# A change to a kernel

A Trainium2 kernel in raw Bass. Each change is traced through the code before it is run; then its result is given, and at the end why.

## The inputs

From the reference program:

~~~python
D_MODEL = 1024
BATCH = 1
SEQ = 512
DEPTH = 1
CHUNK = 128
N_SGU_GROUPS = 8
SGU_WIDTH = D_MODEL
SGU_GROUP_DIM = SGU_WIDTH // N_SGU_GROUPS
N_HEADS = 8
HEAD_DIM = 128
ATTN_WIDTH = N_HEADS * HEAD_DIM
Q_BLOCK = 128
D_FF = -(-8 * D_MODEL // (3 * 256)) * 256
EPS = 1e-6
_IN_SIZES = (SGU_WIDTH, SGU_WIDTH, ATTN_WIDTH, ATTN_WIDTH, ATTN_WIDTH, D_MODEL, D_MODEL, N_HEADS)
IN_WIDTH = sum(_IN_SIZES)
IN_SPLITS = tuple(int(s) for s in np.cumsum(_IN_SIZES)[:-1])
SC_WIDTH = D_MODEL // 4
SC_GROUPS = 4
SC_KERNEL = 3
SB_HEAD_DIM = 64
SB_HEADS = (D_MODEL // 4) // SB_HEAD_DIM
SB_WIDTH = SB_HEADS * SB_HEAD_DIM
SB_BLOCK = 128
SSM_INNER = D_MODEL // 2
SSM_HEAD_DIM = 64
SSM_HEADS = SSM_INNER // SSM_HEAD_DIM
SSM_GROUPS = 2
SSM_STATE = 64
SSM_CONV = 4
SSM_CHUNK = 256
SSM_CONV_DIM = SSM_INNER + 2 * SSM_GROUPS * SSM_STATE
N_BRANCH = 3
FFN_HIDDEN = -(-8 * D_MODEL // (3 * 256)) * 256
NORM_EPS = 1e-6
N_MOD = 6
IN_PROJ = sum(PROJ_SIZES)
def setup_inputs(seed=0):
    out = dict(first_inputs(seed))
    for name, value in second_inputs(seed + 1).items():
        if name != "x":
            out[name + "_2"] = value
    return out
def setup_inputs(seed=0):
    import zlib
    import numpy as np
    out = dict(_drawn_inputs(seed))
    spreads = {}
    factors = {'g_post_mix_2': 3.342,
     'g_pre_ffn_2': 2.841,
     'g_post_ffn_2': 3.59,
     'ssm_conv_b_2': 8.0,
     'ssm_a_log_2': 4.113,
     'ssm_d_2': 7.059,
     'ssm_norm_w_2': 8.0}
    for name, (base, spread) in spreads.items():
        noise = np.random.default_rng([zlib.crc32(name.encode()), seed]).standard_normal(out[name].shape)
        drawn = base * np.exp(spread * noise) if base else spread * noise
        out[name] = __import__('jax').numpy.asarray(drawn.astype(out[name].dtype))
    for name, factor in factors.items():
        out[name] = (out[name] * factor).astype(out[name].dtype)
    return out
~~~

## The kernel

This version passes the check below. Parts that the changes do not touch are left out, as marked.

~~~python
from contextlib import ExitStack
import numpy as np
import concourse.bass as bass
from concourse import mybir
F32 = mybir.dt.float32
F32R = mybir.dt.float32r
ALU = mybir.AluOpType
ACT = mybir.ActivationFunctionType
AX_X = mybir.AxisListType.X
P = 128
TOK = 512
NT = TOK // P
D = 1024
KD = D // P
FF = 2816
KF = FF // P
HEADS = 8
# ... lines 18 to 23 left out
SSM_HD = 64
CONV_K, SHORT_K = 4, 3
PAD = CONV_K
# ... lines 27 to 56 left out
UNITS, FIRST = lay_out_stream()
# ... lines 58 to 62 left out
STILL = Pace()
# ... lines 64 to 72 left out
def build(nc, a, out):
    with ExitStack() as ctx:
        base = 16512
        def at(name, kb, shape, dt=F32):
            return nc.alloc_sbuf_tensor_at(name, shape, dt, offset=base + int(kb * KB))
# ... lines 78 to 88 left out
        A = 96
# ... lines 90 to 109 left out
        act_hi = at("act_hi", A + 0, [P, KF, TOK], F32R)
        act_lo = at("act_lo", A + 44, [P, KF, TOK], F32R)
# ... lines 112 to 114 left out
        sc_lo = at("sc_lo", A + 12, [P, 2, TOK], F32R)
        ssm_hi = at("ssm_hi", A + 16, [P, 4, TOK], F32R)
# ... lines 117 to 123 stand in the diff
        sp_lo = at("sp_lo", A + 40, [P, 1280], F32R)
        conv_tmp = at("conv_tmp", A + 13, [P, TOK])
# ... lines 126 to 136 stand in the diff
        m2_lo = at("m2_lo", A + 56, [P, KD, TOK], F32R)
        sig = at("sig", A + 72, [P, 6, TOK])
        m2_tmp = at("m2_tmp", A + 84, [P, 2, TOK])
        M = 184
        ident_r = at("ident", M, [P, P], F32R)
        ident = ident_r[:].bitcast(F32)
        ones = at("ones", M + 0.5, [P, P])
        mask_qk = at("mask_qk", M + 1, [P, P], F32R)
        mask_st = at("mask_st", M + 1.5, [P, P], F32R)
# ... lines 146 to 151 left out
        mod_acc = at("mod_acc", M + 8.5, [P, 2, 512])
# ... lines 153 to 168 left out
        gain_4 = small("gain_4", KD)
        sgu_g = small("sgu_g", KD)
        bias_f = small("bias_f", 1)
        bias_dt = small("bias_dt", 1)
# ... lines 173 to 176 left out
        shift_col = [small(f"shift{n}", KD) for n in (1, 2)]
# ... lines 178 to 180 left out
        d_col = small("d_col", 4)
# ... lines 182 to 198 left out
        nacs_col = small("nacs_col", NT * HEADS)
        assert base + places[0] * KB <= 229344, places
        bank = ctx.enter_context(nc.psum_tensor("bank", [P, 8, 512], F32))
        def sems(*names):
            return [sem(n) for n in names]
# ... lines 204 to 210 left out
        x_again, wf_split = sems("x_again", "wf_split")
        x_loaded = sems(*(f"x_loaded{t}" for t in range(NT)))
        y_squared, x_squared, y_root, x_root, ln_root = sems("y_squared", "x_squared", "y_root", "x_root", "ln_root")
        xn_a_ready, xn_b_ready, tr_ready = sems("xn_a_ready", "xn_b_ready", "tr_ready")
        h_hi_done, h_lo_done, stats_done, var_ready = sems("h_hi_done", "h_lo_done", "stats_done", "var_ready")
        gain_in, x_added, stored, sq_shifted = sems("gain_in", "x_added", "stored", "sq_shifted")
        c_ready, mod_zero, mod_b_in, mod_summed = sems("c_ready", "mod_zero", "mod_b_in", "mod_summed")
        mod_w_in = sems("mod_w_in0", "mod_w_in1")
        mod_read, mod_out = sems("mod_read", "mod_out")
        row_mm, row_lin, row_ln, row_ready, rows_turned, cols_ready = sems(
            "row_mm", "row_lin", "row_ln", "row_ready", "rows_turned", "cols_ready")
        rows_split = sem("rows_split")
        score_ready, max_ready, prob_ready, prob_scaled = sems("score_ready", "max_ready", "prob_ready", "prob_scaled")
        pt_ready, pt_copied, pv_done, head_out, gated_b = sems("pt_ready", "pt_copied", "pv_done", "head_out", "gated_b")
        wsp_tr, wsp_done, v_normed, sgu_ready = sems("wsp_tr", "wsp_done", "v_normed", "sgu_ready")
        merged, merged_hi, merged_lo = sems("merged", "merged_hi", "merged_lo")
        act_hi_done, act_lo_done = sems("act_hi_done", "act_lo_done")
        pads_zero, conv_even, conv_odd, silu_x, z_silu = sems("pads_zero", "conv_even", "conv_odd", "silu_x", "z_silu")
# ... lines 229 to 236 stand in the diff
        m2_ready, m2_hi_done, m2_lo_done = sems("m2_ready", "m2_hi_done", "m2_lo_done")
        def wait(eng, s, value):
            if not isinstance(value, int) or value > 0:
                eng.wait_ge(s, value)
        def wait_used(eng, n, pace=STILL):
            if n < 0:
                assert pace is STILL
                return
            kind, value = UNITS[n]["used"]
            if kind == "full":
                wait(eng, acc_full, value + pace.by(4 * pace.rounds))
            else:
                wait(eng, mid_used, value + pace.by(pace.mids))
        def wait_full(eng, n, b, pace=STILL):
            wait(eng, acc_full, UNITS[n]["full"] + b + 1 + pace.by(4 * pace.rounds))
        def wait_emptied(eng, n, b, pace=STILL):
            u = UNITS[n]
            wait(eng, emptied[2 * u["half"] + b], u["round"] + 1 + pace.by(pace.rounds))
        def ktiles(t, k, width):
            return t[:, :].rearrange("p (k c) -> p k c", c=width)[:, 0:k, :]
        class Chain:
            def __init__(self, eng, s):
                self.eng, self.sem, self.count, self.turn, self.each = eng, s, 0, None, 0
            def then(self, ins):
                self.count += 1
                ins.then_inc(self.sem, 1)
                self.wait()
            def wait(self):
                v = self.count if self.turn is None else self.count + self.turn * self.each
                self.eng.wait_ge(self.sem, v)
# ... lines 267 to 272 left out
        n_out, n_up, n_dn = FIRST["out"], FIRST["up"], FIRST["down"]
        n_qk2, n_v2, n_x, n_z, n_sc = (FIRST[s] for s in ("sbqk", "sbv", "xbc", "z", "sc"))
        n_mg, n_out2, n_up2, n_dn2 = FIRST["merge"], FIRST["out2"], FIRST["up2"], FIRST["down2"]
        WIDTH = [TOK - P * j for j in range(NT)]
        START = [sum(WIDTH[:j]) for j in range(NT)]
        ATT_TASKS = [(h, i) for h in range(HEADS) for i in range(NT)]
        SB_TASKS = [(h, j) for h in range(SB_HEADS) for j in reversed(range(NT))]
        SSD_TASKS = [(h, j) for h in range(HEADS) for j in range(NT)]
# ... lines 281 to 445 left out
        def _(gp):
# ... lines 447 to 485 left out
            def mod_pair(pair):
                for which, chunk in enumerate(MOD_PAIRS[pair]):
                    m, col = 2 * pair + which, 512 * chunk
                    acc = mod_acc[:, which, :]
                    wait(gp, mod_read, pair)
                    gp.memset(acc, 0.0).then_inc(mod_zero, 1)
                    gp.wait_ge(mod_zero, m + 1)
                    gp.dma_start(mod_acc[0:1, which, :], a["mod_b_2"][:, col:col + 512]).then_inc(mod_b_in, 16)
                    for k in range(KD):
                        s, step = k % 2, KD * m + k
                        for ahead in ([0, 1] if k == 0 else [k + 1] if k + 1 < KD else []):
                            gp.dma_start(mod_raw[:, ahead % 2, :], mod_w[ahead, :, col:col + 512]).then_inc(mod_w_in[ahead % 2], 16)
                        gp.wait_ge(mod_w_in[s], 16 * (step // 2 + 1))
                        then(gp.tensor_scalar(mod_raw[:, s, :], mod_raw[:, s, :], c_silu[:, k:k + 1], None, ALU.mult))
                        if k == 0:
                            gp.wait_ge(mod_b_in, 16 * (m + 1))
                        ins = gp.tensor_tensor(acc, acc, mod_raw[:, s, :], ALU.add)
                        if k + 1 < KD:
                            then(ins)
                        else:
                            ins.then_inc(mod_summed, 1)
                            gp.wait_ge(mod_summed, m + 1)
# ... lines 508 to 515 left out
            for t in range(NT):
                gp.wait_ge(var_ready, t + 1)
                var = mean_var[:, 2 * t + 1:2 * t + 2]
                then(gp.tensor_scalar(var, var, EPS, None, ALU.add))
                gp.tensor_tensor(inv_rms[:, t:t + 1], var, power[:], ALU.pow).then_inc(ln_root, 1)
# ... lines 521 to 526 stand in the diff
                wait_emptied(gp, n_x + c // 2, 1)
                for k in reversed(range(CONV_K)):
                    o = PAD - (CONV_K - 1) + k
                    x, w = xbc_raw[:, c, o:o + TOK], conv_w[:, 6 * k + c:6 * k + c + 1]
                    if k == CONV_K - 1:
                        then(gp.tensor_scalar(xs_t[:, c, :], x, w, conv_b[:, c:c + 1], ALU.mult, ALU.add))
                        continue
                    then(gp.tensor_scalar(conv_tmp[:], x, w, None, ALU.mult))
                    ins = gp.tensor_tensor(xs_t[:, c, :], xs_t[:, c, :], conv_tmp[:], ALU.add)
                    if k > 0:
                        then(ins)
# ... lines 538 to 547 stand in the diff
            post_norm(2)
            mod_pair(5)
        @block.scalar
        def _(act):
            then = Chain(act, act_chain).then
            def split(n, pace=STILL, part=None):
                if n >= len(UNITS):
                    return
                u = UNITS[n]
                s, size = u["slot"], 512 * u["kt"]
                wait(act, raw_in[s], u["raw"] + pace.by(pace.raw[s]))
                wait_used(act, n - 2, pace)
                cols = slice(0, size) if part is None else slice(size // 2 * part, size // 2 * (part + 1))
                ins = act.copy(w_hi[s][:, cols], raw[s][:, cols])
                if part != 0:
                    ins.then_inc(hi_done, 1)
# ... lines 564 to 570 left out
            def hi_part(c, gain, shift, k, g):
# ... lines 572 to 574 left out
                scale, src, dst = gain[:, k:k + 1], turned(k, g), h_hi[:, k, token_half(g)]
# ... lines 576 to 584 left out
            def post_norm(k, n0, units, xn, gain, shift):
# ... lines 586 to 597 left out
                for what, t in steps(ACT_LAST if k == 3 else ACT_STEPS):
                    if what == "q":
                        square_bank(1, t)
                    elif what == "e":
                        act.wait_ge(y_squared, 8 * k + NT + t + 1)
                        act.wait_ge(sq_shifted, 1)
                        act.activation(rms_y[:, t:t + 1], sq_y[:, NT + t:NT + t + 1], ACT.Sqrt,
                                       bias=sq_y[:, t:t + 1]).then_inc(y_root, 1)
# ... lines 606 to 626 left out
            def take(n, b, dst, pace=STILL, func=ACT.Copy, scale=1.0):
                wait_full(act, n, b, pace)
                act.activation(dst, bank[:, 2 * UNITS[n]["half"] + b, :], func, scale=scale).then_inc(
                    emptied[2 * UNITS[n]["half"] + b], 1)
# ... lines 631 to 683 left out
            with act.Fori(0, 2) as i:
                pace = pair_pace(i)
                for j in range(2):
                    split(n_k + j + 1, pace)
                    dst = k_t[:, bass.ds(4 * i + 2 * j, 1), :]
# ... lines 689 to 734 left out
            for s in range(len(SB_TASKS) + 1):
# ... lines 736 to 747 left out
                if s > 0:
                    w = WIDTH[SB_TASKS[s - 1][1]]
                    act.wait_ge(e_ready, s)
                    wait(act, av_done, s - 2)
                    act.activation(att[:, (s - 1) % 2, 0:w], bank[:, 4 + (s - 1) % 2, 0:w], ACT.Exp).then_inc(att_ready, 1)
# ... lines 753 to 758 left out
            for hp in range(2):
                act.wait_ge(av_done, 8 * (hp + 1))
                act.copy(sb_hi[:, hp, :], bank[:, 6 + hp, :]).then_inc(sb_hi_done, 1)
            act.preload_act_table(ACT.Silu)
            for c in range(6):
                act.wait_ge(conv_odd if c % 2 else conv_even, c // 2 + 1)
                act.activation(xs_t[:, c, :], xs_t[:, c, :], ACT.Silu).then_inc(silu_x, 1)
            for c in range(4):
                wait_emptied(act, n_z + c // 2, c % 2)
# ... lines 768 to 789 stand in the diff
                for f in range(2):
                    take(n, f, sig[:, 2 * g + f, :], pace, ACT.Sigmoid)
            def merged_hi_parts(pair, p, pace):
                for f in range(2):
                    act.wait_ge(m2_ready, 2 * pair + f + 1 + pace.by(2))
                    act.copy(m2_hi[:, bass.ds(2 * p + (2 * pair + f), 1), :].rearrange("p a n -> p (a n)"),
                             m2_tmp[:, f, :]).then_inc(m2_hi_done, 1)
            split(n_mg + 1)
            gate_pair(n_mg, 0, STILL)
            for c in range(2):
                act.wait_ge(short_done, c + 1)
                act.copy(sc_hi[:, c, :], sc_raw[:, 4 + c, PAD:PAD + TOK]).then_inc(sc_hi_done, 1)
# ... lines 802 to 804 left out
            for c in range(4):
                act.wait_ge(y_normed, c + 1)
                act.copy(ssm_hi[:, c, :], y_ssm[:, c, :]).then_inc(ssm_hi_done, 1)
# ... lines 808 to 821 left out
        def _(dve):
            chain = Chain(dve, dve_chain)
            then = chain.then
            def split(n, pace=STILL, part=None):
                if n >= len(UNITS):
                    return
                u = UNITS[n]
                s, size = u["slot"], 512 * u["kt"]
                wait(dve, hi_done, n + 1 + pace.by(pace.units))
                cols = slice(0, size) if part is None else slice(size // 2 * part, size // 2 * (part + 1))
                ins = dve.tensor_tensor(w_lo[s][:, cols], raw[s][:, cols], w_hi[s][:, cols].bitcast(F32), ALU.subtract)
                if part != 0:
                    ins.then_inc(lo_done, 1)
            def take(n, b, dst, pace=STILL):
                wait_full(dve, n, b, pace)
                dve.tensor_copy(dst, bank[:, 2 * UNITS[n]["half"] + b, :]).then_inc(emptied[2 * UNITS[n]["half"] + b], 1)
# ... lines 838 to 842 left out
            def lo_part(c, gain, shift, k, g):
                src, hi, lo = turned(k, g), h_hi[:, k, token_half(g)].bitcast(F32), h_lo[:, k, token_half(g)]
# ... lines 845 to 864 left out
            def post_norm(k, n0, units, old, xn, gain, shift):
# ... lines 866 to 870 left out
                wait(dve, gain_in, 16 * k)
                for j in range(units):
                    split(n0 + j + 1)
                    if k >= 2 and j == 0:
                        mod_gate(k + 2, k, 4 if k == 2 else 6)
# ... lines 876 to 881 stand in the diff
                    split(n0 + units + j + 1)
                for what, t in steps(DVE_LAST if k == 3 else DVE_STEPS):
                    if what == "m":
                        gain_bank(1, t)
                    elif what == "x":
# ... lines 887 to 895 left out
                        for half in range(2):
                            was = strips(old[:, t, HALVES[half]]) if k == 0 else x_part(t, half)
                            dve.scalar_tensor_tensor(x_part(t, half), y_part(k, t, half), inv_rms[:, t:t + 1], was,
                                                     ALU.mult, ALU.add).then_inc(x_added, 1)
# ... lines 900 to 925 left out
            def hidden(n0, which):
                def tile(n, m_hi, m_lo, j, pace):
                    wait_emptied(dve, n, 0, pace)
                    wait_full(dve, n, 1, pace)
                    wait(dve, lo_done, n + 2 + pace.by(pace.units))
                    up = 2 * UNITS[n]["half"] + 1
                    dve.tensor_tensor(bank[:, 4 + j, :], bank[:, up, :], silu_t[:, j, :], ALU.mult).then_inc(emptied[up], 1)
                    dve.wait_ge(act_hi_done, KF * which + (n - n0) + 1 + pace.by(2))
                    dve.tensor_tensor(m_lo, bank[:, 4 + j, :], m_hi.bitcast(F32), ALU.subtract).then_inc(act_lo_done, 1)
# ... lines 935 to 937 left out
                with dve.Fori(0, KF // 2 - 1) as i:
                    pace = pair_pace(i)
                    for j in range(2):
                        n, m = n0 + 2 + j, bass.ds(2 * i + (j + 2), 1)
                        split(n + 1, pace)
# ... lines 943 to 952 stand in the diff
                dve.wait_ge(mod_read, pair + 1)
                dve.tensor_tensor(gain_row[:, 0:512], gain_row[:, 0:512], bank[:, b, :], ALU.mult)
                dve.tensor_tensor(gain_row[:, 512:1024], gain_row[:, 512:1024], bank[:, b + 1, :], ALU.mult).then_inc(mod_out, 1)
            def split_rows(src, dst):
                then(dve.tensor_scalar(dst[:], h_hi[:, 0, :].bitcast(F32), 0.0, None, ALU.mult))
                then(dve.tensor_copy(dst[0:HEADS, :], src))
                dve.tensor_tensor(dst[32:32 + HEADS, :], src, dst[0:HEADS, :].bitcast(F32), ALU.subtract).then_inc(rows_split, 1)
            for what, t in steps(DVE_HEAD):
                if what == "n":
                    dve.wait_ge(x_root, t + 1)
                    for cols, ready in zip(HALVES, (xn_a_ready, xn_b_ready)):
                        dve.tensor_scalar(xn_1[:, t, cols], x_in[:, t, cols], inv_rms[:, t:t + 1], None, ALU.mult).then_inc(ready, 1)
# ... lines 965 to 986 left out
            ra, rb = row_a[0:HEADS, :], row_b[0:HEADS, :]
# ... lines 988 to 1027 left out
            for t in range(NT):
                dve.wait_ge(ln_root, t + 1)
                dve.tensor_scalar(v_sgu[:, t, :], v_sgu[:, t, :], mean_var[:, 2 * t:2 * t + 1], inv_rms[:, t:t + 1],
                                  ALU.subtract, ALU.mult).then_inc(v_normed, 1)
            dve.wait_ge(gated_b, KD)
            for f in range(KD):
# ... lines 1034 to 1037 left out
                wait(dve, merged_hi, f - 1)
                then(dve.scalar_tensor_tensor(
                    m.rearrange("p (c t) -> p c t", t=P), bank[:, 4 + f % 2, :].rearrange("p (c t) -> p c t", t=P),
                    sgu_g[:, f:f + 1], b_sp[:, f, :].unsqueeze(1).broadcast_to([P, NT, P]), ALU.mult, ALU.add))
                wait_emptied(dve, n, f % 2)
                then(dve.tensor_tensor(m, m, u_act[:, f % 2, :], ALU.mult))
                then(dve.scalar_tensor_tensor(m, gates[:, f, :], 1.0, m, ALU.add, ALU.mult))
                dve.tensor_tensor(m, m, q_t[:, f, :], ALU.add).then_inc(merged, 1)
                dve.wait_ge(merged_hi, f + 1)
                dve.scalar_tensor_tensor(mrg_lo[:, f, :], m, 0.5, mrg_hi[:, f, :].bitcast(F32), ALU.mult,
                                         ALU.subtract).then_inc(merged_lo, 1)
# ... lines 1049 to 1055 stand in the diff
                    split(n_qk2 + j + 1)
                if j == 0:
                    wait_full(dve, n_qk2, 1)
                    b = 2 * UNITS[n_qk2]["half"] + 1
# ... lines 1060 to 1074 stand in the diff
            dve.tensor_tensor_scan(rb, rb, rb, 0.0, ALU.add, ALU.bypass).then_inc(row_ready, 1)
            split(n_x + 1)
            dve.wait_ge(pads_zero, 1)
            def convolve(c, k):
                o = PAD - (CONV_K - 1) + k
                x, w, out_c = xbc_raw[:, c, o:o + TOK], conv_w[:, 6 * k + c:6 * k + c + 1], xs_t[:, c, :]
# ... lines 1081 to 1085 left out
                else:
                    dve.scalar_tensor_tensor(out_c, x, w, out_c, ALU.mult, ALU.add).then_inc(conv_even, 1)
            for s in range(len(SB_TASKS) + 2):
# ... lines 1089 to 1103 left out
                for q in SB_QUARTERS[s - 1] if 0 < s <= len(SB_TASKS) else []:
                    m = q // 4
                    if q % 4 == 3:
                        take(n_x + m, 1, xbc_raw[:, 2 * m + 1, PAD:PAD + TOK] if m < 3 else z_t[:, 2 * m - 5, :])
                        split(n_x + m + 2, part=0)
            for hp in range(2):
                dve.wait_ge(sb_hi_done, hp + 1)
                dve.tensor_tensor(sb_lo[:, hp, :], bank[:, 6 + hp, :], sb_hi[:, hp, :].bitcast(F32), ALU.subtract).then_inc(sb_lo_done, 1)
            dve.wait_ge(rows_turned, 1)
            dve.tensor_copy(dt_col[:], bank[:, 5, 0:NT * HEADS])
            dve.tensor_scalar(nacs_col[:], bank[:, 5, NT * HEADS:2 * NT * HEADS], -1.0, None, ALU.mult).then_inc(cols_ready, 1)
            dve.wait_ge(av_done, len(SB_TASKS))
# ... lines 1116 to 1155 stand in the diff
            wait_emptied(dve, n_sc + 1, 1)
            wait_emptied(dve, n_sc + 2, 0)
            wait_emptied(dve, n_sc + 2, 1)
            wait_emptied(dve, n_sc, 0)
            wait_emptied(dve, n_sc, 1)
            for c in range(2):
                p_, o_ = sc_raw[:, 2 + c, :], sc_raw[:, 4 + c, PAD:PAD + TOK]
# ... lines 1163 to 1166 left out
                dve.tensor_tensor(o_, o_, sc_raw[:, c, PAD:PAD + TOK], ALU.mult).then_inc(short_done, 1)
            for c in range(2):
                dve.wait_ge(sc_hi_done, c + 1)
                dve.tensor_tensor(sc_lo[:, c, :], sc_raw[:, 4 + c, PAD:PAD + TOK], sc_hi[:, c, :].bitcast(F32), ALU.subtract).then_inc(sc_lo_done, 1)
            dve.wait_ge(ss_ready, 1)
            dve.tensor_scalar(ms_ssm[:], bank[:, 4, 0:2 * NT], 1.0 / 256, EPS, ALU.mult, ALU.add).then_inc(ms2_ready, 1)
            split(n_mg + 2)
            dve.wait_ge(rr_ready, 1)
# ... lines 1175 to 1181 stand in the diff
                dve.scalar_tensor_tensor(y_ssm[:, c, :], y_ssm[:, c, :], norm_w[:, c:c + 1], bank[:, 4 + c // 2, :],
                                         ALU.mult, ALU.mult).then_inc(y_normed, 1)
            for c in range(4):
                dve.wait_ge(ssm_hi_done, c + 1)
                dve.tensor_tensor(ssm_lo[:, c, :], y_ssm[:, c, :], ssm_hi[:, c, :].bitcast(F32), ALU.subtract).then_inc(ssm_lo_done, 1)
            def merge(n, pair, p, pace):
# ... lines 1188 to 1218 left out
        def _(pe):
# ... lines 1220 to 1231 left out
            def feature_tile(n, f, pace=STILL, ks=range(KD)):
                u = UNITS[n]
                if ks[0] == 0:
                    wait(pe, lo_done, n + 1 + pace.by(pace.units))
                    wait(pe, emptied[2 * u["half"] + f], u["round"] + pace.by(pace.rounds))
                for k in ks:
                    feature_part(n, f, k)
# ... lines 1239 to 1268 left out
            def f_pairs(n0, turns):
                with pe.Fori(0, turns) as i:
                    for j in range(2):
                        for f in range(2):
                            feature_tile(n0 + j, f, pair_pace(i))
# ... lines 1274 to 1301 left out
            def down(n0, which):
                if which == 1:
                    with pe.Fori(0, 2) as c:
                        for j in range(6):
                            u = UNITS[n0 + j]
                            pe.wait_ge(act_lo_done, KF * which + u["k0"] + u["kt"])
                            token_unit(n0 + j, act_hi, act_lo, u["k0"], j == 0, j == 5, down_pace(c))
                    return
                for j in range(10):
# ... lines 1311 to 1316 stand in the diff
                    pe.wait_ge(h_lo_done, 2 * KD * c + KD)
                for t in (2 * g, 2 * g + 1):
# ... lines 1319 to 1325 left out
            def last_pair(n0, x_hi, x_lo, c, xn):
                first = UNITS[n0 - 1]["used"][0] == "full"
                for g in range(2):
                    for n in (n0, n0 + 1):
# ... lines 1330 to 1332 left out
                        wait(pe, lo_done, n + 1)
                        for t in (2 * g, 2 * g + 1):
                            ts = slice(P * t, P * t + P)
                            if n == n0 and first:
                                wait(pe, emptied[t], u["round"])
# ... lines 1338 to 1346 left out
            def narrow():
# ... lines 1348 to 1350 left out
                    ins = pe.matmul(bank[0:40, 4, :], both[:, k, :], h_lo[:, k, :], start=False, stop=k == KD - 1)
                ins.then_inc(row_mm, 1)
# ... lines 1353 to 1359 stand in the diff
                pe.wait_ge(mod_summed, 2 * pair + 2)
                for w in range(2):
                    ins = pe.matmul(bank[:, b + w, :], ones[:], mod_acc[:, w, :], start=True, stop=True)
                ins.then_inc(mod_read, 1)
            def head_row(h):
                return head_sel[:, h:h + 1].to_broadcast([P, P])
# ... lines 1366 to 1414 left out
            for f in range(KD):
                feature_tile(n_u + f // 2, f % 2)
                if f % 2 == 1:
                    pe.wait_ge(v_normed, NT)
                    pe.wait_ge(wsp_done, 2)
                    for g in (f - 1, f):
                        wait(pe, merged, g - 1)
                        for c in range(NT):
                            ins = pe.matmul(bank[:, 4 + g % 2, P * c:P * c + P], v_sgu[:, c, P * g:P * g + P], w_sp_t[:, g, :],
                                            start=True, stop=True)
# ... lines 1425 to 1438 stand in the diff
                wait_emptied(pe, n_qk2 + 1, f)
            for t in range(NT):
                wait_emptied(pe, n_v2, t)
            def eighth(r):
                feature_tile(n_x + r // 8, (r // 4) % 2, ks=range(2 * (r % 4), 2 * (r % 4) + 2))
            for s in range(len(SB_TASKS) + 2):
                if s < len(SB_TASKS):
                    h, j = SB_TASKS[s]
                    rows, w = slice(SSM_HD * (h % 2), SSM_HD * (h % 2) + SSM_HD), WIDTH[j]
                    wait(pe, att_ready, s - 1)
# ... lines 1449 to 1451 left out
                if 1 <= s <= len(SB_TASKS):
# ... lines 1453 to 1460 left out
                    for sp in (sp_hi, sp_lo):
                        ins = pe.matmul(o[:, 0:w], neg_suffix[:], sp[:, START[j]:START[j] + w], start=False, stop=sp is sp_lo,
                                        skip_group_check=True)
# ... lines 1464 to 1466 left out
                if s >= 2:
                    h, j = SB_TASKS[s - 2]
                    pe.wait_ge(att_ready, s - 1)
                    rows = slice(SSM_HD * (h % 2), SSM_HD * (h % 2) + SSM_HD)
# ... lines 1471 to 1488 left out
            for j in range(NT):
                for c in range(4):
                    ins = pe.transpose(bank[:, 4 + j, P * c:P * c + P], xs_t[:, c, P * j:P * j + P], ident[:])
                ins.then_inc(xs_turned, 1)
            for s in range(8):
                g, j = divmod(s, NT)
                rows = slice(SSM_HD * g, SSM_HD * g + SSM_HD)
                if s < 4:
                    pe.wait_ge(xdt_done, s + 1)
                else:
                    pe.wait_ge(cb_done, s - 3)
                pe.matmul(bank[:, 4 + s % 4, 0:WIDTH[j]], xs_t[rows, 4, P * j:P * j + P], xs_t[rows, 5, P * j:TOK],
# ... lines 1501 to 1526 stand in the diff
            def branches(n, pace):
                u = UNITS[n]
                hi, lo = ktiles(w_hi[u["slot"]], 8, 256), ktiles(w_lo[u["slot"]], 8, 256)
                wait(pe, lo_done, n + 1 + pace.by(pace.units))
                for f in range(2):
                    fs = slice(P * f, P * f + P)
                    wait(pe, emptied[2 + f], u["round"] + pace.by(pace.rounds))
# ... lines 1534 to 1540 left out
            for g in range(2):
                for t in range(NT):
                    for c in (2 * g, 2 * g + 1):
                        q = NT * g + t
                        ins = pe.matmul(bank[:, 4, q:q + 1], z_t[:, c, P * t:P * t + P], ones[:, 0:1],
                                        start=(c % 2 == 0), stop=(c % 2 == 1))
            ins.then_inc(ss_ready, 1)
            gate_unit(n_mg + 1, STILL)
            pe.wait_ge(rr_diags, 1)
            for g in range(2):
# ... lines 1551 to 1557 stand in the diff
            pe.wait_ge(ssm_lo_done, 4)
            pe.wait_ge(mod_out, 4)
            branches(n_mg + 3, STILL)
            with pe.Fori(0, 3) as p:
                for g in range(3):
                    gate_unit(n_mg + 4 + g, merge_pace(p))
                branches(n_mg + 7, merge_pace(p))
# ... lines 1565 to 1589 left out
~~~

## The check

Each version is built for the chip and then run in the instruction-level simulator with its race detector on. The run must end, and the outputs must be finite and agree with the reference within bounds. A version can fail by a data race, a semaphore race, a deadlock, NaN or inf, wrong values, a read of memory that it has not written, or a refusal by the build. The simulator fills memory that was never written with NaN and refuses most reads of bytes that still belong to an earlier tile. The race detector takes semaphore waits and drains, with what follows from them, as order. Queue order serves between TensorE's matmuls and transposes, except in the row-tile case below; on another engine it does not order a compute instruction's write after an earlier compute instruction's read, whatever the distance. It also counts as data races, when nothing orders them, two engines on one PSUM bank and 32-partition quadrant, reads included; two matmuls from different row tiles of one tiling mode into one bank and quadrant; and two Pool instructions in which different Q7 cores both read or both write the same 16 partitions, the cores being counted from each operand's start partition. A wait on an engine's compute instruction covers its earlier compute instructions. Most reads of SBUF or PSUM bytes last written under another tensor's name are refused, padding included.

## Change 1, to the kernel above

~~~diff
--- before.py
+++ after.py
@@ -117,7 +117,7 @@
         ssm_lo = at("ssm_lo", A + 24, [P, 4, TOK], F32R)
         qk2 = at("qk2", A + 16, [P, 4, TOK])
         v2 = at("v2", A + 24, [P, NT, 256])
-        sc_raw = at("sc_raw", A + 16, [P, 6, TOK + PAD])
+        sc_raw = at("sc_raw", A + 18, [P, 6, TOK + PAD])
         z_t = at("z_t", A + 32, [P, 4, TOK])
         y_ssm = at("y_ssm", A + 40, [P, 4, TOK])
         sp_hi = at("sp_hi", A + 8, [P, 1280], F32R)
@@ -126,11 +126,13 @@
         xs_t = at("xs_t", A + 48, [P, 6, TOK])
         sp_tmp = at("sp_tmp", A + 60, [P, 2, TOK])
         att = at("att", A + 64, [P, 2, TOK])
-        xdt = at("xdt", A + 60, [P, NT, TOK])
+        xdt = at("xdt", A + 60, [P, NT * HEADS, 2 * SSM_HD], F32R)
+        xdt_tmp = at("xdt_tmp", A + 76, [P, NT, TOK])
         xbc_raw = at("xbc_raw", A + 68, [P, 6, TOK + PAD])
-        cb = at("cb", A + 68, [P, 2, 1280])
-        decay = at("decay", A + 78, [P, 2, TOK])
-        g_ssd = at("g_ssd", A + 82, [P, 2, TOK])
+        cb = at("cb", A + 8, [P, 2, 1280])
+        decay = [at(f"decay{j}", A + kb, [P, TOK - P * j]) for j, kb in enumerate((56, 58, 30.5, 59.5))]
+        g_hi = at("g_hi", A + 76, [P, 1280], F32R)
+        g_lo = at("g_lo", A + 81, [P, 1280], F32R)
         a_rows = at("a_rows", A + 86, [P, TOK], F32R)
         rr_diag = at("rr_diag", A + 68, [P, 2 * NT, P])
         m2_hi = at("m2_hi", A + 40, [P, KD, TOK], F32R)
@@ -229,8 +231,10 @@
         z2_ready, ln_done, sp_ready, e_ready, att_ready, av_done, sb_hi_done, sb_lo_done = sems(
             "z2_ready", "ln_done", "sp_ready", "e_ready", "att_ready", "av_done", "sb_hi_done", "sb_lo_done")
         short_done, sc_hi_done, sc_lo_done = sems("short_done", "sc_hi_done", "sc_lo_done")
-        xs_turned, xdt_done, cb_ready, cb_done = sems("xs_turned", "xdt_done", "cb_ready", "cb_done")
-        dec_ready, dec_done, g_ready, ys_done, y_pair = sems("dec_ready", "dec_done", "g_ready", "ys_done", "y_pair")
+        xs_turned, xdt_done, xdt_hi_done, xdt_lo_done, cb_ready, cb_done = sems(
+            "xs_turned", "xdt_done", "xdt_hi_done", "xdt_lo_done", "cb_ready", "cb_done")
+        dec_ready, dec_done, g_ready, g_hi_done, g_lo_done, ys_done, y_head, y_pair = sems(
+            "dec_ready", "dec_done", "g_ready", "g_hi_done", "g_lo_done", "ys_done", "y_head", "y_pair")
         y_gated, sq_done, ss_ready, ms2_ready, rr_ready = sems("y_gated", "sq_done", "ss_ready", "ms2_ready", "rr_ready")
         rr_diags, rr_spread = sems("rr_diags", "rr_spread")
         y_normed, ssm_hi_done, ssm_lo_done = sems("y_normed", "ssm_hi_done", "ssm_lo_done")
@@ -521,6 +525,7 @@
             post_norm(0)
             mod_pair(1)
             mod_pair(2)
+            mod_pair(3)
             post_norm(1)
             gp.wait_ge(pads_zero, 1)
             for c in (1, 3, 5):
@@ -538,10 +543,17 @@
                     else:
                         ins.then_inc(conv_odd, 1)
                         gp.wait_ge(conv_odd, c // 2 + 1)
-            mod_pair(3)
-            for c in range(4):
+            def square_y(c):
                 gp.wait_ge(y_gated, c + 1)
                 gp.tensor_tensor(z_t[:, c, :], y_ssm[:, c, :], y_ssm[:, c, :], ALU.mult).then_inc(sq_done, 1)
+            for s, (h, j) in enumerate(SSD_TASKS):
+                cols = slice(START[j], START[j] + WIDTH[j])
+                gp.wait_ge(g_hi_done, s + 1)
+                wait(gp, ys_done, s - 3)
+                gp.tensor_tensor(g_lo[:, cols], decay[j][:], g_hi[:, cols].bitcast(F32), ALU.subtract).then_inc(g_lo_done, 1)
+                if s % 8 == 6 and s > 8:
+                    square_y(s // 8 - 1)
+            square_y(3)
             gp.wait_ge(ms2_ready, 1)
             gp.tensor_tensor(rr_ssm[:], ms_ssm[:], power[:, 0:1].to_broadcast([P, 2 * NT]), ALU.pow).then_inc(rr_ready, 1)
             mod_pair(4)
@@ -768,22 +780,32 @@
                 act.activation(z_t[:, c, :], z_t[:, c, :], ACT.Silu).then_inc(z_silu, 1)
             take(n_sc, 0, sc_raw[:, 0, PAD:PAD + TOK])
             act.preload_act_table(ACT.Exp)
+            for j in range(NT):
+                act.wait_ge(xdt_done, j + 1)
+                act.copy(xdt[:, HEADS * j:HEADS * j + HEADS, 0:SSM_HD],
+                         xdt_tmp[:, j, :].rearrange("p (h d) -> p h d", d=SSM_HD)).then_inc(xdt_hi_done, 1)
             for s in range(8):
                 g, j = divmod(s, NT)
                 act.wait_ge(cb_ready, s + 1)
                 act.copy(cb[:, g, START[j]:START[j] + WIDTH[j]], bank[:, 4 + s % 4, 0:WIDTH[j]]).then_inc(cb_done, 1)
-            for s, (h, j) in enumerate(SSD_TASKS):
-                w = WIDTH[j]
-                act.wait_ge(dec_ready, s + 1)
-                wait(act, g_ready, s - 1)
-                act.activation(decay[:, s % 2, 0:w], bank[:, 4 + s % 2, 0:w], ACT.Exp,
-                               bias=nacs_col[:, HEADS * j + h:HEADS * j + h + 1]).then_inc(dec_done, 1)
+            for s in range(len(SSD_TASKS) + 1):
+                if s < len(SSD_TASKS):
+                    h, j = SSD_TASKS[s]
+                    act.wait_ge(dec_ready, s + 1)
+                    wait(act, g_lo_done, s - 3)
+                    act.activation(decay[j][:], bank[:, 4 + s % 2, 0:WIDTH[j]], ACT.Exp,
+                                   bias=nacs_col[:, HEADS * j + h:HEADS * j + h + 1]).then_inc(dec_done, 1)
+                if s > 0:
+                    j = SSD_TASKS[s - 1][1]
+                    act.wait_ge(g_ready, s)
+                    wait(act, ys_done, s - 4)
+                    act.copy(g_hi[:, START[j]:START[j] + WIDTH[j]], decay[j][:]).then_inc(g_hi_done, 1)
                 if s in (0, 1):
                     split(n_sc + 2, part=s)
-                if s == 16:
+                if s == 17:
                     take(n_sc + 1, 0, sc_raw[:, 2, PAD:PAD + TOK])
-                if s in (17, 18):
-                    split(n_mg, part=s - 17)
+                if s in (18, 19):
+                    split(n_mg, part=s - 18)
             take(n_sc + 2, 0, sc_raw[:, 4, PAD:PAD + TOK])
             act.preload_act_table(ACT.Sigmoid)
             def gate_pair(n, g, pace):
@@ -876,6 +898,8 @@
                         dve.wait_ge(mod_out, 3 + k)
                 for t in range(NT):
                     gain_bank(0, t)
+                if k == 1:
+                    mod_columns(3, gain_4, True)
                 if k == 3:
                     dve.tensor_scalar(sq_y[:, 0:NT], sq_y[:, 0:NT], EPS, None, ALU.add).then_inc(sq_shifted, 1)
                 for j in range(units - 1):
@@ -943,10 +967,11 @@
                         tile(n, act_hi[:, m, :].rearrange("p a n -> p (a n)"), act_lo[:, m, :].rearrange("p a n -> p (a n)"), j, pace)
             def mod_columns(pair, dst, scale):
                 dve.wait_ge(mod_read, pair + 1)
+                src = bank[:, 7, KD * pair:KD * pair + KD]
                 if scale:
-                    ins = dve.scalar_tensor_tensor(dst[:], bank[:, 7, 0:KD], 1.0, dst[:], ALU.add, ALU.mult)
+                    ins = dve.scalar_tensor_tensor(dst[:], src, 1.0, dst[:], ALU.add, ALU.mult)
                 else:
-                    ins = dve.tensor_copy(dst[:], bank[:, 7, 0:KD])
+                    ins = dve.tensor_copy(dst[:], src)
                 ins.then_inc(mod_out, 1)
             def mod_gate(pair, k, b):
                 dve.wait_ge(gain_in, 16 * k)
@@ -1049,7 +1074,9 @@
             post_norm(0, n_out, 2, x_in, xn_2, gain_2, None)
             hidden(n_up, 0)
             dve.wait_ge(small_2_in, 16 * SMALL_2)
+            dve.wait_ge(mod_read, 3)
             mod_columns(1, gain_3, True)
+            mod_columns(2, shift_col[1], False)
             post_norm(1, n_dn, 6, None, xn_1, gain_3, shift_col[0])
             for j in range(2):
                 if j > 0:
@@ -1060,15 +1087,14 @@
                     dve.tensor_scalar(qk2[:, 1, :], bank[:, b, :], SSM_HD ** -0.5, None, ALU.mult).then_inc(emptied[b], 1)
                 else:
                     take(n_qk2 + j, 1, qk2[:, 3, :])
+            dve.memset(xbc_raw[:, :, 0:PAD], 0.0).then_inc(pads_zero, 1)
             split(n_v2 + 1)
+            dve.wait_ge(row_mm, 2)
+            then(dve.tensor_scalar(ra, bank[0:HEADS, 4, :], bias_dt[0:HEADS, :], None, ALU.add))
+            dve.tensor_tensor(ra, ra, bank[32:32 + HEADS, 4, :], ALU.add).then_inc(row_lin, 1)
             for t in range(1, NT, 2):
                 wait_full(dve, n_v2, t)
                 dve.tensor_copy(v2[:, t, :], bank[:, t, 0:256]).then_inc(emptied[t], 1)
-            mod_columns(2, shift_col[1], False)
-            dve.memset(xbc_raw[:, :, 0:PAD], 0.0).then_inc(pads_zero, 1)
-            dve.wait_ge(row_mm, 2)
-            then(dve.tensor_scalar(ra, bank[0:HEADS, 4, :], bias_dt[0:HEADS, :], None, ALU.add))
-            dve.tensor_tensor(ra, ra, bank[32:32 + HEADS, 4, :], ALU.add).then_inc(row_lin, 1)
             dve.wait_ge(row_ln, 2)
             then(dve.scalar_tensor_tensor(ra, ra, 0.0, rb, ALU.max, ALU.add))
             then(dve.tensor_scalar(rb, ra, a_neg[0:HEADS, :], -1.0, ALU.mult, ALU.mult))
@@ -1116,40 +1142,46 @@
             dve.memset(sc_raw[:, 2:4, 0:PAD], 0.0).then_inc(pads_zero, 1)
             for j in range(NT):
                 dve.wait_ge(xs_turned, j + 1)
-                dve.tensor_tensor(xdt[:, j, :].rearrange("p (h d) -> p h d", d=SSM_HD),
+                dve.tensor_tensor(xdt_tmp[:, j, :].rearrange("p (h d) -> p h d", d=SSM_HD),
                                   bank[:, 4 + j, :].rearrange("p (h d) -> p h d", d=SSM_HD),
                                   dt_col[:, HEADS * j:HEADS * j + HEADS].unsqueeze(2).broadcast_to([P, HEADS, SSM_HD]),
                                   ALU.mult).then_inc(xdt_done, 1)
-            take(n_sc, 1, sc_raw[:, 1, PAD:PAD + TOK])
             dve.wait_ge(row_ready, 1)
             split_rows(rb, a_rows)
-            def gate_z(c):
+            for j in range(NT):
+                cols = slice(HEADS * j, HEADS * j + HEADS)
+                dve.wait_ge(xdt_hi_done, j + 1)
+                dve.tensor_tensor(xdt[:, cols, SSM_HD:], xdt_tmp[:, j, :].rearrange("p (h d) -> p h d", d=SSM_HD),
+                                  xdt[:, cols, 0:SSM_HD].bitcast(F32), ALU.subtract).then_inc(xdt_lo_done, 1)
+            take(n_sc, 1, sc_raw[:, 1, PAD:PAD + TOK])
+            def finish_head(h):
+                c, rows = h // 2, slice(SSM_HD * (h % 2), SSM_HD * (h % 2) + SSM_HD)
+                o = bank[:, 6 + h % 2, :]
+                dve.wait_ge(ys_done, NT * (h + 1))
+                then(dve.scalar_tensor_tensor(y_ssm[rows, c, :], xs_t[rows, c, :], d_col[rows, c:c + 1], o[0:SSM_HD, :],
+                                              ALU.mult, ALU.add))
+                dve.tensor_tensor(y_ssm[rows, c, :], y_ssm[rows, c, :], o[SSM_HD:P, :], ALU.add).then_inc(y_head, 1)
+            def finish_pair(c):
+                dve.wait_ge(y_head, 2 * c + 2)
                 dve.wait_ge(z_silu, c + 1)
-                dve.wait_ge(y_pair, c + 1)
                 dve.tensor_tensor(y_ssm[:, c, :], y_ssm[:, c, :], z_t[:, c, :], ALU.mult).then_inc(y_gated, 1)
             for s, (h, j) in enumerate(SSD_TASKS):
-                w, g = WIDTH[j], h // 4
                 dve.wait_ge(dec_done, s + 1)
                 if s == 0:
                     dve.wait_ge(cb_done, 8)
-                wait(dve, ys_done, s - 1)
-                dve.tensor_tensor(g_ssd[:, s % 2, 0:w], decay[:, s % 2, 0:w], cb[:, g, START[j]:START[j] + w],
-                                  ALU.mult).then_inc(g_ready, 1)
+                dve.tensor_tensor(decay[j][:], decay[j][:], cb[:, h // 4, START[j]:START[j] + WIDTH[j]], ALU.mult).then_inc(g_ready, 1)
                 if s in (0, 1):
                     split(n_sc + 2, part=s)
-                if s == 16:
+                if j == 3 and h > 0:
+                    finish_head(h - 1)
+                if s == 17:
                     take(n_sc + 1, 1, sc_raw[:, 3, PAD:PAD + TOK])
-                if s in (17, 18):
-                    split(n_mg, part=s - 17)
-                if s % 8 == 2 and s > 8:
-                    finish_pair = (s - 8) // 8
-                    dve.wait_ge(ys_done, 8 * (finish_pair + 1))
-                    dve.scalar_tensor_tensor(y_ssm[:, finish_pair, :], xs_t[:, finish_pair, :], d_col[:, finish_pair:finish_pair + 1],
-                                             bank[:, 6 + finish_pair % 2, :], ALU.mult, ALU.add).then_inc(y_pair, 1)
-                    gate_z(finish_pair)
-            dve.wait_ge(ys_done, len(SSD_TASKS))
-            dve.scalar_tensor_tensor(y_ssm[:, 3, :], xs_t[:, 3, :], d_col[:, 3:4], bank[:, 7, :], ALU.mult, ALU.add).then_inc(y_pair, 1)
-            gate_z(3)
+                if s in (18, 19):
+                    split(n_mg, part=s - 18)
+                if j == 1 and h > 0 and h % 2 == 0:
+                    finish_pair(h // 2 - 1)
+            finish_head(HEADS - 1)
+            finish_pair(3)
             take(n_sc + 2, 1, sc_raw[:, 5, PAD:PAD + TOK])
             split(n_mg + 1)
             wait_emptied(dve, n_sc + 1, 0)
@@ -1175,7 +1207,6 @@
             for q in range(2 * NT):
                 ins = dve.tensor_scalar(rr_diag[:, q, :], ident[:], rr_ssm[:, q:q + 1], None, ALU.mult)
             ins.then_inc(rr_diags, 1)
-            mod_columns(3, gain_4, True)
             split(n_mg + 3)
             for c in range(4):
                 dve.wait_ge(rr_spread, c // 2 + 1)
@@ -1311,6 +1342,9 @@
                     u = UNITS[n0 + j]
                     pe.wait_ge(act_lo_done, KF * which + u["k0"] + u["kt"])
                     token_unit(n0 + j, act_hi, act_lo, u["k0"], j % 6 == 0, j == 5, STILL)
+                    if j == 5:
+                        pe.wait_ge(mod_out, 3)
+                        mod_columns(3)
                 last_pair(n0 + 10, act_hi, act_lo, 2, xn_1)
             def turn_half(c, xn, g):
                 if g == 1:
@@ -1353,7 +1387,7 @@
             def mod_columns(pair):
                 pe.wait_ge(mod_summed, 2 * pair + 2)
                 for q in range(KD):
-                    ins = pe.matmul(bank[:, 7, q:q + 1], mod_acc[:, q // 4, P * (q % 4):P * (q % 4) + P], ones[:, 0:1],
+                    ins = pe.matmul(bank[:, 7, KD * pair + q:KD * pair + q + 1], mod_acc[:, q // 4, P * (q % 4):P * (q % 4) + P], ones[:, 0:1],
                                     start=True, stop=True)
                 ins.then_inc(mod_read, 1)
             def mod_gate(pair, b):
@@ -1425,14 +1459,15 @@
                         ins.then_inc(sgu_ready, 1)
             out_chunks(n_out, mrg_hi, mrg_lo, merged_lo, 1, xn_2)
             first_pair(1, xn_2, n_up)
-            f_pairs(n_up + 2, KF // 2 - 1)
+            f_pairs(n_up + 2, 5)
             mod_columns(1)
+            f_pairs(n_up + 12, KF // 2 - 6)
+            mod_columns(2)
             down(n_dn, 0)
             first_pair(2, xn_1, n_qk2)
             pe.wait_ge(wf_split, 4)
             narrow()
             token_unit(n_v2, h_hi, h_lo, 0, True, True, STILL, 256)
-            mod_columns(2)
             pe.wait_ge(row_lin, 2)
             for f in range(2):
                 wait_emptied(pe, n_qk2, f)
@@ -1501,26 +1536,23 @@
                           start=True, stop=True).then_inc(cb_ready, 1)
             pe.wait_ge(cb_done, 8)
             pe.wait_ge(rows_split, 2)
-            for s in range(len(SSD_TASKS) + 2):
+            pe.wait_ge(xdt_lo_done, NT)
+            for s in range(len(SSD_TASKS) + 3):
                 if s < len(SSD_TASKS):
-                    (h, j), b = SSD_TASKS[s], 4 + s % 2
-                    w = WIDTH[j]
+                    (h, j), o = SSD_TASKS[s], bank[:, 4 + s % 2, :]
                     wait(pe, dec_done, s - 1)
-                    if w > P:
-                        pe.matmul(bank[:, b, P:w], head_row(h), a_rows[:, P * j + P:TOK], start=True, stop=True)
-                    pe.matmul(bank[:, b, 0:P], head_row(h), a_rows[:, P * j:P * j + P], start=True, stop=False)
-                    pe.matmul(bank[:, b, 0:P], ident_r[:], mask_st[:], start=False, stop=True).then_inc(dec_ready, 1)
-                    if s % 2 == 0:
-                        r = s // 2
-                        feature_tile(n_sc + 1 + r // 8, (r // 4) % 2, ks=range(2 * (r % 4), 2 * (r % 4) + 2))
-                if s >= 2:
-                    h, j = SSD_TASKS[s - 2]
-                    rows = slice(SSM_HD * (h % 2), SSM_HD * (h % 2) + SSM_HD)
-                    pe.wait_ge(g_ready, s - 1)
-                    if h % 2 == 0 and j == 0:
-                        wait(pe, y_pair, h // 2 - 1)
-                    pe.matmul(bank[rows, 6 + (h // 2) % 2, P * j:TOK], xdt[:, j, SSM_HD * h:SSM_HD * h + SSM_HD], g_ssd[:, s % 2, 0:WIDTH[j]],
-                              start=(j == 0), stop=(j == NT - 1)).then_inc(ys_done, 1)
+                    pe.matmul(o[:, 0:WIDTH[j]], head_row(h), a_rows[:, P * j:TOK], start=True, stop=True)
+                    pe.matmul(o[:, 0:P], ident_r[:], mask_st[:], start=False, stop=True, skip_group_check=True).then_inc(dec_ready, 1)
+                    feature_tile(n_sc + 1 + s // 16, (s // 8) % 2, ks=range(s % 8, s % 8 + 1))
+                if s >= 3:
+                    h, j = SSD_TASKS[s - 3]
+                    pe.wait_ge(g_lo_done, s - 2)
+                    if j == 0:
+                        wait(pe, y_head, h - 1)
+                    for g in (g_hi, g_lo):
+                        ins = pe.matmul(bank[:, 6 + h % 2, P * j:TOK], xdt[:, HEADS * j + h, :], g[:, START[j]:START[j] + WIDTH[j]],
+                                        start=(j == 0 and g is g_hi), stop=(j == NT - 1 and g is g_lo))
+                    ins.then_inc(ys_done, 1)
             def gate_unit(n, pace):
                 for f in range(2):
                     feature_tile(n, f, pace)
@@ -1551,7 +1583,6 @@
                 for t in range(NT):
                     ins = pe.matmul(bank[:, 4 + g, P * t:P * t + P], ones[:], rr_diag[:, NT * g + t, :], start=True, stop=True)
                 ins.then_inc(rr_spread, 1)
-            mod_columns(3)
             gate_unit(n_mg + 2, STILL)
             pe.wait_ge(sb_lo_done, 2)
             pe.wait_ge(sc_lo_done, 2)
~~~

### Trace

Step 1, inventory.
- Layout: `sc_raw` moves to A+18. `xdt` becomes [P,32,128] F32R at A+60. `xdt_tmp` is new at A+76, `cb` moves to A+8, `decay` becomes four tiles, and `g_hi`/`g_lo` replace `g_ssd`.
- Semaphores: `xdt_hi_done`, `xdt_lo_done`, `g_hi_done`, `g_lo_done` and `y_head` are added.
- Pool: `mod_pair(3)` moves before `post_norm(1)`, an SSD loop writes `g_lo`, and squares are interleaved as `square_y`.
- ACT: copies the high half of `xdt`. Its SSD loop has 33 trips, with exp and then the `g_hi` copy one task behind.
- DVE: `mod_columns` uses bank 7 columns 8*pair, and pairs 2 and 3 move earlier. The pads memset and the row work are reordered. `xdt` low halves, `finish_head` and `finish_pair` are new.
- PE: `mod_columns` calls move, `f_pairs` is cut in two, decay matmuls are merged, and value matmuls take hi and lo into bank 6 + h%2, three tasks behind.

Step 2, layout in KB from A. `sc_raw` is 6*516*4 = 12384 bytes, so 18 to 30.1. `decay[2]` is 256*4 = 1 KB, 30.5 to 31.5, below `z_t` at 32. `decay[0]` is 56 to 58, `decay[1]` 58 to 59.5 and `decay[3]` 59.5 to 60. `xdt` is 60 to 76, `xdt_tmp` 76 to 84, `g_hi` 76 to 81, `g_lo` 81 to 86, and `a_rows` starts at 86. `cb` is 8 to 18 and ends where `sc_raw` begins. No two of these that live together overlap, apart from the reuse examined next.

Step 3, does `decay` destroy the B and C rows in `xs_t[:, 4:6]` (56 to 60) too early? Their last readers are the eight cb matmuls. ACT waits `act.wait_ge(cb_ready, s + 1)` up to 8 before its first exp. `finish_head` reads only `xs_t` chunks 0 to 3, which end at 56. The reuse is ordered.

Step 4, does `cb` land on live data? Bytes 8 to 18 held `sp_hi`, `conv_tmp` and the start of `qk2`. ACT has waited for `av_done` 16 and for all three `conv_odd` counts, so PE and Pool are finished there. The first `cb` read on DVE follows `wait_ge(cb_done, 8)`.

Step 5, `xdt`. DVE writes `xdt_tmp` after `xs_turned`, ACT rounds it after `xdt_done`, and DVE subtracts after `xdt_hi_done` j+1. DVE reaches that wait after all four `xdt_done` increments, so there is no cycle. PE waits `xdt_lo_done` 4. ACT first writes `g_hi` over `xdt_tmp` after `g_ready` 1, which covers DVE's earlier reads and, through `xdt_hi_done`, ACT's own. Every column 0 to 127 of each `xdt` entry is written under that name.

Step 6, slots in the SSD pipeline. Exp of task s rewrites `decay[j]`, last used by task s-4, and waits `g_lo_done` s-3, exactly that task's count. The `g_hi` copy in trip s is for task s-1, whose slot was used by task s-5, and it waits `ys_done` s-4. Pool writes `g_lo` for task s and waits `ys_done` s-3. At s=4 these are 1, 0 (skipped) and 1, and at s=31 they are 28, 27 and 28. The counts match the slots. PE rewrites bank 4+s%2 after `dec_done` s-1, the count of task s-2.

Step 7, PSUM accumulation. The full-width decay matmul has `start=True`. The mask matmul has `start=False` on columns 0 to 127, whose bits are now set, so by the Trainium skill's PSUM page it adds. For the values, the `g_hi` matmul at j=0 starts the group over all 512 columns, and the later seven add. Rows 0 to 63 take the high half of `xdt` and rows 64 to 127 the low half, which `finish_head` sums through `o[0:SSM_HD, :]` and `o[SSM_HD:P, :]`. Each DVE instruction takes one PSUM input, so the operands are legal.

Step 8, DVE's program order in the SSD loop. Who increments `y_head`, and when? Only `finish_head`, on DVE itself, with one increment per head. It is called under `if j == 3 and h > 0: finish_head(h - 1)`. Since `SSD_TASKS` runs h outer and j inner, s = 4h + j:
- s=0 to 3 (h=0): no call.
- s=7 (h=1, j=3): `finish_head(0)` waits `ys_done` 4, then `y_head` becomes 1.
- s=11 (h=2, j=3): `finish_head(1)`, `y_head` becomes 2.
- s=15: `finish_head(2)`, `y_head` becomes 3.

`finish_pair` is called under `if j == 1 and h > 0 and h % 2 == 0: finish_pair(h // 2 - 1)`. The first trip meeting this is h=2, j=1, s=9, giving `finish_pair(0)`. Its first line is `dve.wait_ge(y_head, 2 * c + 2)`, so DVE waits for 2. At s=9 only head 0 has been finished, two trips earlier, and `y_head` is 1.

Step 9, can anything else raise it? `y_head` appears elsewhere only in PE's `wait(pe, y_head, h - 1)`, which is a wait. The missing increment comes from `finish_head(1)` at s=11, behind the blocked wait on DVE's own queue. The skill describes the Vector queue as strict FIFO, so the later instruction cannot overtake. The loop is unrolled Python, with no rebinding of h or j inside either helper. DVE therefore stops at s=9.

Step 10, what follows. DVE issued `g_ready` 10 and no more. ACT stops at its wait for `g_ready` 11, Pool stops for lack of `g_hi_done` 11, and PE stops for `g_lo_done` 11. Nothing breaks the wait. Later trips share the fault: `finish_pair(1)` at s=17 wants 4 where `finish_head(3)` comes at s=19.

Step 11, does DVE reach s=9? `finish_head(0)` at s=7 needs `ys_done` 4, which needs `g_lo_done` 4 and so `g_ready` 4, already issued. PE at head 1 skips its wait (value 0). Pool's first square is at s=14, so it does not block here. The trip is reached.

Step 12, earlier moved pieces. `mod_pair(3)` waits `mod_read` 3, supplied by PE's `mod_columns(2)` before `down`. PE's `mod_out` 3 comes from DVE's pairs 0, 1 and 2 before `post_norm(1)`, and DVE's wait for `mod_read` 4 follows PE's j=5 call. `wait_ge(mod_read, 3)` keeps DVE's read of bank 7 behind PE's pair 2 write. `f_pairs` covers 5+5 turns, the former 10, starting at n_up+2 and n_up+12. Bodies such as `token_unit` are left out, but no printed line gives a race here.

Step 13, weighing. The self-wait on `y_head` holds on every schedule and is met in the middle of the SSD loop. No earlier fault was found in the printed lines. The forecast is that the run stops with DVE waiting for `y_head` 2 and the other engines waiting behind it.

Verdict before the run: it deadlocks (chance of passing: 3 in 100).

### Result

The version deadlocked.

~~~text
DeadlockException: Deadlock detected!
simulate(): machine quiescent with 33 timeline(s) still parked — deadlock:
  core 0 I-1490: parked on SemWait { wait: SyncWait { sync_type: semaphore, id: 200, ant_name: Some("g_hi_done"), wait_mode: sem_ge_imm, wait_value: Some(11), wait_reg: None }, receive_overhead_ns: 8 }
  core 0 I-2956: parked on SemWait { wait: SyncWait { sync_type: semaphore, id: 199, ant_name: Some("g_ready"), wait_mode: sem_ge_imm, wait_value: Some(11), wait_reg: None }, receive_overhead_ns: 4 }
  core 0 I-4725: parked on SemWait { wait: SyncWait { sync_type: semaphore, id: 203, ant_name: Some("y_head"), wait_mode: sem_ge_imm, wait_value: Some(2), wait_reg: None }, receive_overhead_ns: 11 }
  core 0 I-590: parked on SemWait { wait: SyncWait { sync_type: semaphore, id: 106, ant_name: Some("lo_done"), wait_mode: sem_ge_imm, wait_value: Some(78), wait_reg: None }, receive_overhead_ns: 0 }
  core 0 I-9607: parked on SemWait { wait: SyncWait { sync_type: semaphore, id: 201, ant_name: Some("g_lo_done"), wait_mode: sem_ge_imm, wait_value: Some(11), wait_reg: None }, receive_overhead_ns: 29 }
[cut]
~~~

## Trying a fix

Steps 8 and 9 found this fault: the message's I-4725, parked on y_head at wait_value 2, is DVE in `finish_pair(0)`. The parked g_ready, g_hi_done and g_lo_done waits for 11 are its followers from step 10. The pair must come after its second head.

~~~diff
--- before.py
+++ after.py
@@ -1179,5 +1179,5 @@
                 if s in (18, 19):
                     split(n_mg, part=s - 18)
-                if j == 1 and h > 0 and h % 2 == 0:
+                if j == 1 and h > 1 and h % 2 == 1:
                     finish_pair(h // 2 - 1)
             finish_head(HEADS - 1)
~~~

Pairs 0, 1 and 2 now finish at s=13, 21 and 29, after heads 1, 3 and 5 at s=11, 19 and 23, so the y_head waits for 2, 4 and 6 are already supplied. Pool squares them at s=14, 22 and 30, one trip after DVE, and closes no cycle. The tail keeps its order. The remaining risk is a race or wrong value in the later half that the stop hid, likely small. Chance of passing: 84 in 100.

The patched version passed the check.

The pass confirms that the new test feeds every `y_head` wait; the patched version was not run on a chip. The forecast's "heads 1, 3 and 5 at s=11, 19 and 23" is wrong in its last number: `finish_head(5)` runs at h=6, j=3, s=27, still before s=29. The patch cures the fault and keeps the whole change. By the printed order, calling `finish_pair` right after `finish_head` at j=3 of an even h would also feed those waits; that version was not run.

## Why change 1 failed

The deciding rule is in the code's own order, with the Trainium skill's statement that the Vector queue is strict FIFO: a wait cannot be met by an increment that stands later on the same queue. Before the change one branch of the loop did both parts in one trip: it waited for `ys_done`, which PE increments, then incremented `y_pair`, and `gate_z`, called directly afterwards, waited for that count. A chip would hang too.

The trace in hindsight. The trace's forecast was right. Step 8 decided it, and step 9 closed the way out by showing that no other line increments `y_head`. Step 10's second case, `finish_pair(1)` at s=17 against `finish_head(3)` at s=19, also holds, and the patched test moves that call as well. The patched version settles steps 2 to 7 for the simulator: layout, slot counts and the split sums stand there unchanged. Step 12 rested partly on left-out bodies such as `token_unit`, as it said, and the pass closes that for the simulator as well.

To carry over. When a finishing step is split in two on one in-order engine, list the trip of each increment and the trip of the wait that needs it; a wait whose needed increment stands only later on the same queue, in the same trip or a later one, can never be met.
